# A change to a kernel

A Trainium2 kernel in Tile for eight cores. Each change is traced through the code before it is run; then its result is given, and at the end why.

## The inputs

From the reference program:

~~~python
D_MODEL = 1024
BATCH = 1
SEQ = 1024
DEPTH = 1
PLE_DIM = 256
RMS_EPS = 1e-6
RET_HEADS = 8
RET_HEAD_DIM = 64
RET_WIDTH = RET_HEADS * RET_HEAD_DIM
RET_CHUNK = 128
RET_GN_EPS = 1e-5
ROPE_BASE = 10000.0
RWKV_HEADS = 8
RWKV_HEAD_DIM = 64
RWKV_WIDTH = RWKV_HEADS * RWKV_HEAD_DIM
DECAY_LORA = 64
AAA_LORA = 64
GATE_LORA = 128
RWKV_GN_EPS = 64e-5
L2_EPS = 1e-12
PEER_HEADS = 8
PEER_N_KEYS = 128
PEER_N_EXPERTS = PEER_N_KEYS * PEER_N_KEYS
PEER_QUERY_DIM = 256
PEER_HALF = PEER_QUERY_DIM // 2
PEER_TOPK = 16
PEER_TOKEN_BLOCK = 128
RET_SIZES = (RET_WIDTH, RET_WIDTH, RET_WIDTH, RET_WIDTH)
RWKV_SIZES = (RWKV_WIDTH, RWKV_WIDTH, RWKV_WIDTH, DECAY_LORA, AAA_LORA, GATE_LORA)
GATE_SIZES = (D_MODEL, D_MODEL)
RET_COLS = sum(RET_SIZES)
RWKV_COLS = sum(RWKV_SIZES)
GATE_COLS = sum(GATE_SIZES)
IN_COLS = RET_COLS + RWKV_COLS + GATE_COLS
kernel_name = 'hybrid_retention_rwkv7_peer_block'
~~~

The reference program's inputs, by name, type and shape, before any split over the cores:

~~~text
x: bfloat16 [1, 1024, 1024]
p: bfloat16 [1, 1, 1024, 256]
g_mix: bfloat16 [1, 1024]
w_in: bfloat16 [1, 1024, 5888]
ret_gn_g: bfloat16 [1, 512]
rwkv_mu: bfloat16 [1, 1792]
rwkv_w0: bfloat16 [1, 512]
rwkv_w_up: bfloat16 [1, 64, 512]
rwkv_a0: bfloat16 [1, 512]
rwkv_a_up: bfloat16 [1, 64, 512]
rwkv_g_up: bfloat16 [1, 128, 512]
rwkv_k_k: bfloat16 [1, 512]
rwkv_k_a: bfloat16 [1, 512]
rwkv_r_k: bfloat16 [1, 8, 64]
rwkv_gn_g: bfloat16 [1, 512]
rwkv_gn_b: bfloat16 [1, 512]
w_ret_br: bfloat16 [1, 512, 1024]
w_rwkv_br: bfloat16 [1, 512, 1024]
w_o: bfloat16 [1, 1024, 1024]
g_ffn: bfloat16 [1, 1024]
w_pq: bfloat16 [1, 1024, 2048]
peer_sub_keys: bfloat16 [1, 8, 2, 128, 128]
peer_u: bfloat16 [1, 16384, 1024]
peer_v: bfloat16 [1, 16384, 1024]
g_ple: bfloat16 [1, 1024]
w_ple_gate: bfloat16 [1, 1024, 1024]
w_ple_up: bfloat16 [1, 256, 1024]
g_final: bfloat16 [1024]
~~~

## The kernel

This version passes the check below. Parts that the changes do not touch are left out, as marked.

~~~python
import numpy as np
import concourse.bass as bass
import concourse.tile as tile
from concourse import mybir
BF = mybir.dt.bfloat16
F16 = mybir.dt.float16
F32 = mybir.dt.float32
I32 = mybir.dt.int32
ACTF = mybir.ActivationFunctionType
OP = mybir.AluOpType
AX = mybir.AxisListType
GROUPS = [list(range(8))]
CORES = ("core_a", "core_b", "hbm")
DBG = None
NB = 8
NGR = 3
TB = 128 // NB
def input_shard_spec():
    c = CORES
    s2 = (None, c)
    s3 = (None, None, c)
    return {
        "p": (None, None, c, None),
        "ret_gn_g": s2, "rwkv_w0": s2, "rwkv_a0": s2, "rwkv_k_k": s2, "rwkv_k_a": s2,
        "rwkv_gn_g": s2, "rwkv_gn_b": s2,
        "rwkv_r_k": (None, c, None),
        "rwkv_w_up": s3, "rwkv_a_up": s3, "rwkv_g_up": s3,
        "peer_u": (None, c, None), "peer_v": (None, c, None),
    }
def _tables():
    t = np.arange(1024)
    inv = 10000.0 ** (-np.arange(32, dtype=np.float64) * 2.0 / 64)
# ... lines 33 to 51 left out
def kernel(tc, ins, outs):
    nc = tc.nc
    V, S, G, T = nc.vector, nc.scalar, nc.gpsimd, nc.tensor
    def dbg(name, ap, dt=None):
        if DBG is None:
            return
        d = nc.dram_tensor("dbg_" + name, list(ap.shape), ap.dtype)
        nc.sync.dma_start(out=d[...] if False else d[tuple(slice(None) for _ in ap.shape)], in_=ap)
        DBG["dbg_" + name] = 1
    pid = nc.sync.partition_id()
# ... lines 62 to 67 left out
    for blk in range(2):
# ... lines 69 to 83 left out
    iota = np.tile(np.arange(128, dtype=np.float32)[None], (128, 1))
# ... lines 85 to 87 left out
    for nme, a in [("eye", eye), ("perm", perm), ("cen", cen2), ("i64", i64), ("bd1", bd1), ("bd64", bd64),
                   ("mkar", mk_ar), ("mklo", mk_lo), ("mkret", mk_ret), ("iota", iota)]:
        offs[nme] = (o, a.shape[1])
        o += a.shape[1]
    CW = o
# ... lines 93 to 99 left out
    NCAND = len(code)
    code_np = np.tile(np.array(code, np.int32)[None], (128, 1))
    keyid_np = np.tile(np.tile(np.arange(128, dtype=np.int32), 4)[None], (128, 1))
    icd = nc.inline_tensor(np.concatenate([code_np, keyid_np], 1), name="icodes")
# ... lines 104 to 107 left out
    with ExitStack() as es:
        cp = es.enter_context(tc.tile_pool(name="consts", bufs=1))
        wp = es.enter_context(tc.tile_pool(name="weights", bufs=1))
        def sb(pool, shape, dt, name, tag=None, **kw):
            return pool.tile(shape, dt, name=name, tag=tag or name, **kw)
        x_d = ins["x"][0]
        bp_cm = tc.tile_pool(name="ph1base", bufs=1)
        bp = bp_cm.__enter__()
        xp_cm = tc.tile_pool(name="ph0", bufs=1)
        xp = xp_cm.__enter__()
        S.preload_act_table_set("natural_log_exp_and_others")
        xall = sb(xp, [128, 8, 1024], BF, "xall")
        xv = x_d.rearrange("(i p) d -> p i d", p=128)
        gmix = sb(xp, [128, 1024], BF, "gmix")
        nc.sync.dma_start(out=xall[:, 0:1, :], in_=xv[:, 0:1, :])
        nc.sync.dma_start(out=gmix[:], in_=ins["g_mix"][0:1, :].broadcast_to([128, 1024]))
        nc.sync.dma_start(out=xall[:, 1:3, :], in_=xv[:, 1:3, :])
        c16 = sb(cp, [128, CW], F16, "c16")
        nc.sync.dma_start(out=c16[:], in_=c16d[:, :])
        nc.sync.dma_start(out=xall[:, 3:5, :], in_=xv[:, 3:5, :])
        nc.sync.dma_start(out=xall[:, 5:8, :], in_=xv[:, 5:8, :])
        C = {n: c16[:, a:a + w] for n, (a, w) in offs.items()}
        w6 = sb(bp, [128, 8, 704], BF, "w6")
        wi = ins["w_in"][0].rearrange("(k p) c -> p k c", p=128)
        nc.sync.dma_start(out=w6[:, :, 0:256], in_=wi[:, :, 3584:3840])
        for j, base in enumerate([2048, 2560, 3072, 0, 512, 1024, 1536]):
            nc.sync.dma_start(out=w6[:, :, 256 + 64 * j:320 + 64 * j], in_=wi[:, :, bass.ds(pid * 64 + base, 64)])
        lora = sb(bp, [128, 128], BF, "lora")
        nc.sync.dma_start(out=lora[0:64, 0:64], in_=ins["rwkv_w_up"][0])
        nc.sync.dma_start(out=lora[64:128, 0:64], in_=ins["rwkv_a_up"][0])
        nc.sync.dma_start(out=lora[:, 64:128], in_=ins["rwkv_g_up"][0])
        smk = sb(bp, [128, 512], F16, "smk")
        nc.sync.dma_start(out=smk[:], in_=smd[:, :])
        cbf = sb(cp, [128, 192], BF, "cbf")
        nc.sync.dma_start(out=cbf[:], in_=cbfd[:, :])
        eyeb = cbf[:, 0:128]
        i64b = cbf[:, 128:192]
        tab = sb(bp, [128, 2, 1024], F16, "tab")
        tabv = tabs[:, :].rearrange("(hh p) t -> p hh t", p=128)
        nc.sync.dma_start(out=tab[:], in_=tabv[:, bass.ds(pid * 2, 2), :])
        gct = sb(bp, [64, 1], F32, "gct")
        nc.sync.dma_start(out=gct[:], in_=gcs[bass.ds(pid * 64, 64), :])
        x_own = sb(cp, [128, 1024], BF, "x_own")
        nc.sync.dma_start(out=x_own[:], in_=x_d[bass.ds(pid * 128, 128), :])
        ic = sb(cp, [128, NCAND + 512], I32, "ic")
        nc.sync.dma_start(out=ic[:], in_=icd[:, :])
        epst = sb(cp, [128, 8], F32, "epst")
        for j, vv in enumerate([1e-6, 1e-5, 64e-5, 0.5 * np.log(2.0 ** 17), 1.0]):
            G.memset(epst[:, j:j + 1], float(vv))
        prm = sb(cp, [128, 16], BF, "prm")
        G.memset(prm[:], 0.0)
        def col(j, lo, src):
            n = src.shape[0]
            G.dma_start(out=prm[lo:lo + n, j:j + 1], in_=src.unsqueeze(1))
        mu = ins["rwkv_mu"][0]
        pidg = nc.gpsimd.partition_id()
        col(0, 0, mu[1536:1664])
        col(1, 0, mu[1664:1792])
        for hf in (0, 64):
            for j, base in enumerate([0, 512, 1024]):
                col(2 + j, hf, mu[bass.ds(pidg * 64 + base, 64)])
            for j, nme in enumerate(["rwkv_w0", "rwkv_a0", "rwkv_k_k", "rwkv_k_a", "rwkv_gn_g", "rwkv_gn_b"]):
                col(5 + j, hf, ins[nme][0])
            col(11, hf, ins["rwkv_r_k"][0, 0])
        col(12, 0, ins["ret_gn_g"][0])
        pf = sb(cp, [128, 32], F32, "pf")
        V.tensor_copy(out=pf[:, 0:16], in_=prm[:])
        V.tensor_scalar(pf[:, 16:21], pf[:, 0:5], -1.0, 1.0, OP.mult, OP.add)
        V.tensor_scalar(pf[:, 21:23], pf[:, 5:7], 0.5, None, OP.mult)
        V.tensor_scalar(pf[:, 23:24], pf[:, 7:8], -1.0, None, OP.mult)
        V.tensor_scalar(pf[:, 24:25], pf[:, 8:9], 0.5, None, OP.mult)
        V.tensor_scalar(pf[:, 25:26], pf[:, 8:9], -0.5, 1.0, OP.mult, OP.add)
        V.tensor_scalar(pf[:, 26:27], pf[:, 12:13], 0.5, None, OP.mult)
        wbr = sb(wp, [128, 8, 1024], BF, "wbr", tag="wbr")
        nc.sync.dma_start(out=wbr[0:64], in_=ins["w_ret_br"][0].rearrange("(r p) c -> p r c", p=64))
        nc.sync.dma_start(out=wbr[64:128], in_=ins["w_rwkv_br"][0].rearrange("(r p) c -> p r c", p=64))
        wo = sb(wp, [128, 8, 1024], BF, "wo", tag="wo")
        nc.sync.dma_start(out=wo[:], in_=ins["w_o"][0].rearrange("(k p) c -> p k c", p=128))
        uT = sb(wp, [128, 8, 2048], BF, "uT")
        kT = sb(wp, [128, 16, 128], BF, "kT")
        hT = sb(bp, [128, 8, 1024], F16, "hT")
        hTo = sb(cp, [128, 8, 128], F16, "hTo", tag="osb", bufs=2)
        psp = es.enter_context(tc.tile_pool(name="ps", bufs=1, space=bass.MemoryType.PSUM))
        def PG(shape, dt=F32, name="g"):
            return psp.tile(shape, dt, name=name, tag="g", bufs=6)
        def PXT(shape, name="X"):
            return psp.tile(shape, F32, name=name, tag="X", bufs=2)
        def order(later, earlier):
            tc.add_manual_dep(later.ins, earlier.ins.name, mybir.DependencyInfo(mybir.DependencyClass.NoSync, mybir.DependencyReason.DATA), reason="act table order")
        def rms_h(src, dst, gt, name, n_eps=0, dma=None):
            junk = sb(cp, [128, 1024], F16, name + "j", tag="rmsj", bufs=1)
            ss = sb(cp, [128, 2], F32, name + "s", tag="rmss", bufs=4)
            S.activation(out=junk[:], in_=src, func=ACTF.Square, accum_out=ss[:, 0:1])
            S.activation(out=ss[:, 1:2], in_=ss[:, 0:1], func=ACTF.Ln, bias=epst[:, 0:1], scale=1.0 / 1024)
            S.activation(out=ss[:, 1:2], in_=ss[:, 1:2], func=ACTF.Exp, scale=-0.5)
            V.scalar_tensor_tensor(dst, src, ss[:, 1:2], gt, OP.mult, OP.mult)
        def transpose8(src, dst, dt, ident, evac):
            pt = PG([128, 8, 128], dt, "tp")
            for k in range(8):
                T.transpose(pt[:, k, :], src[:, k * 128:(k + 1) * 128], ident)
            evac(dst, pt[:])
        def acopy(o_, i_):
            S.copy(out=o_, in_=i_)
        def vcopy(o_, i_):
            V.tensor_copy(out=o_, in_=i_)
        def h_tile(src, dst, i, evac):
            h_ = sb(xp, [128, 1024], F16, f"h{i}", tag="htok", bufs=2)
            rms_h(src, h_[:], gmix[:], f"h{i}")
            transpose8(h_, dst, F16, C["eye"], evac)
        for i in range(8):
            h_tile(xall[:, i, :], hT[:, :, i * 128:(i + 1) * 128], i, acopy if i % 3 == 2 else vcopy)
        dbg("hT", hT[:])
        h_tile(x_own[:], hTo[:], "own", acopy)
        xp_cm.__exit__(None, None, None)
        xp_cm = tc.tile_pool(name="ph1", bufs=1, reuse_waits="tile")
        xp = xp_cm.__enter__()
        def proj(dst, c0, m, n0, n1):
            for k in range(8):
                T.matmul(dst, lhsT=w6[:, k, c0:c0 + m], rhs=hT[:, k, n0:n1], start=(k == 0), stop=(k == 7))
        def W(shape, dt, name, tag=None, bufs=1):
            return xp.tile(shape, dt, name=name, tag=tag or name, bufs=bufs)
        wlal = W([128, 1024], F16, "wlal")
# ... lines 230 to 249 left out
        rkv = []
        zcol = W([128, 1], F16, "zcol")
        G.memset(zcol[:], 0.0)
        pb = PG([128, 8], name="pb")
        bnd = W([128, 4], F32, "bnd")
        for j in range(3):
            for hf in range(2):
                for k in range(8):
                    T.matmul(pb[hf * 64:hf * 64 + 64, j:j + 1], lhsT=w6[:, k, 256 + 64 * j:320 + 64 * j],
                             rhs=(hT[:, k, 511:512] if hf else zcol[:]), start=(k == 0), stop=(k == 7))
        vcopy(bnd[:, 0:3], pb[:, 0:3])
        for j in range(3):
            pz = PG([128, 512], name="pz2")
            for hf in range(2):
                proj(pz[hf * 64:hf * 64 + 64, :], 256 + 64 * j, 64, hf * 512, (hf + 1) * 512)
            z1 = W([128, 512], F32, f"rkv{j}")
            S.activation(out=z1[:], in_=pz[:], func=ACTF.Copy, scale=pf[:, 18 + j:19 + j])
            V.scalar_tensor_tensor(z1[:, 1:512], pz[:, 0:511], pf[:, 2 + j:3 + j], z1[:, 1:512], OP.mult, OP.add)
            V.scalar_tensor_tensor(z1[:, 0:1], bnd[:, j:j + 1], pf[:, 2 + j:3 + j], z1[:, 0:1], OP.mult, OP.add)
            rkv.append(z1)
# ... lines 270 to 272 left out
        for hf in range(2):
            T.matmul(plw[hf * 64:hf * 64 + 64, :], lhsT=lora[0:64, 0:64], rhs=wlal[0:64, hf * 512:(hf + 1) * 512], start=True, stop=True)
        pla = PG([128, 512], name="pla")
        for hf in range(2):
            T.matmul(pla[hf * 64:hf * 64 + 64, :], lhsT=lora[64:128, 0:64], rhs=wlal[64:128, hf * 512:(hf + 1) * 512], start=True, stop=True)
        lw = W([128, 512], F32, "lw")
        S.activation(out=lw[:], in_=plw[:], func=ACTF.Tanh, scale=0.5, bias=pf[:, 21:22])
# ... lines 280 to 284 left out
        for hf in range(2):
# ... lines 286 to 296 left out
        order(S.activation(out=Ep[:], in_=cum[:], func=ACTF.Exp), pl_)
        S.activation(out=Em[:], in_=cum[:], func=ACTF.Exp, scale=-1.0)
        V.tensor_tensor(Ex[:], cum[:], lw[:], OP.subtract)
        S.activation(out=Ex[:], in_=Ex[:], func=ACTF.Exp)
# ... lines 301 to 303 left out
        S.activation(out=sq[:], in_=kx[:], func=ACTF.Square)
# ... lines 305 to 308 left out
        S.activation(out=rs[:], in_=rs[:], func=ACTF.Ln, scale=float(2.0 ** 17))
        e_kk = S.activation(out=rs[:], in_=rs[:], func=ACTF.Exp, scale=-0.5, bias=epst[:, 3:4])
        V.tensor_tensor(kx[:], kx[:], rs[:], OP.mult)
        AR = W([128, 8, 2, 64], BF, "AR")
# ... lines 313 to 337 left out
        H = [slice(0, 64), slice(64, 128)]
        def mm(out_, l, r, start, stop=True):
            T.matmul(out_, lhsT=l, rhs=r, start=start, stop=stop, skip_group_check=True)
        btv = bt[:].rearrange("p (c t) -> p c t", t=64)
# ... lines 342 to 346 left out
        for nme, src, ident, dst in [("v", vbv, C["cen"], Vt), ("b", btv, i64b, Bt), ("k", ktv, i64b, Kt)]:
# ... lines 348 to 352 left out
        NTR = W([128, 8, 128], F16, "NTR")
        AKR = W([128, 8, 128], F16, "AKR")
        for nme, src, dst in [("b", btv, NTR), ("k", ktv, AKR)]:
# ... lines 356 to 364 left out
        for hf in range(2):
# ... lines 366 to 368 left out
        NT = W([128, 8, 64], F16, "NT", tag="NT", bufs=2)
        V.tensor_copy(out=NT[:], in_=NTR[:, :, 0:64])
        PX = [PXT([128, 4, 128], name=f"PX{g}") for g in range(2)]
# ... lines 372 to 406 left out
        for hf in range(2):
# ... lines 408 to 410 left out
        V.tensor_copy(out=Mt[:], in_=pm[:])
        for hf in range(2):
# ... lines 413 to 416 left out
        P_ = W([128, 8, 64], F16, "P_")
        G.memset(P_[:], 0.0)
        pst = PG([128, 8, 64], name="pst")
        for hf in range(2):
# ... lines 421 to 428 left out
        py = PG([128, 8, 64], name="py")
        for hf in range(2):
# ... lines 431 to 438 left out
        for hf in range(2):
# ... lines 440 to 454 left out
        for hf in range(2):
# ... lines 456 to 465 left out
        for src, ident, dst in [(vr, C["cen"], Vr), (Kr, C["i64"], Kk)]:
# ... lines 467 to 483 left out
        for c in range(7):
            V.tensor_tensor(Sf[:, c + 1, :], Sf[:, c, :], pkv[:, c, :], OP.add)
            V.tensor_scalar(Sf[:, c + 1, :], Sf[:, c + 1, :], gct[:, 0:1], None, OP.mult)
        vcopy(Sb[:], Sf[:, 0:8, :])
        thg = sb(cp, [128, 2048], F16, "thg")
        for n in range(8):
            pg = PG([128, 256], name="pg")
            wg = sb(xp, [128, 8, 256], BF, f"wg{n}", tag="wg", bufs=2)
            nc.sync.dma_start(out=wg[:], in_=wi[:, :, 3840 + n * 256:3840 + (n + 1) * 256])
            for k in range(8):
                T.matmul(pg[:], lhsT=hTo[:, k, :], rhs=wg[:, k, :], start=(k == 0), stop=(k == 7))
            t_g = S.activation(out=thg[:, n * 256:(n + 1) * 256], in_=pg[:], func=ACTF.Tanh, scale=0.5)
            order(t_g, e_kk)
        p_own = sb(xp, [128, 256], BF, "p_own")
        nc.sync.dma_start(out=p_own[:], in_=ins["p"][0, 0])
        wup = sb(xp, [128, 2, 1024], BF, "wup", tag="wg", bufs=2)
        nc.sync.dma_start(out=wup[:], in_=ins["w_ple_up"][0].rearrange("(k p) c -> p k c", p=128))
        pT = sb(xp, [128, 2, 128], BF, "pT")
        pt = PG([128, 2, 128], BF, "ptp")
        for k in range(2):
            T.transpose(pt[:, k, :], p_own[:, k * 128:(k + 1) * 128], eyeb)
        vcopy(pT[:], pt[:])
        pup = sb(cp, [128, 1024], F16, "pup")
        for n in range(2):
            pg = PG([128, 512], name="pg")
            for k in range(2):
                T.matmul(pg[:], lhsT=pT[:, k, :], rhs=wup[:, k, n * 512:(n + 1) * 512], start=(k == 0), stop=(k == 1))
            S.activation(out=pup[:, n * 512:(n + 1) * 512], in_=pg[:], func=ACTF.Copy, scale=0.5)
        pl2 = S.preload_act_table_set("natural_log_exp_and_others")
        order(pl2, t_g)
        order(pl2, t_gr)
        pyf = py[:].rearrange("p c t -> p (c t)")
        sqy = W([128, 512], F16, "sqy", tag="sqk")
        yw = W([128, 512], F32, "yw", tag="Em")
        S.activation(out=sqy[:], in_=pyf, func=ACTF.Square)
        pvv = PG([128, 512], name="pvv")
        T.matmul(pvv[:], lhsT=C["bd64"], rhs=sqy[:], start=True, stop=True)
        order(S.activation(out=rs[:], in_=pvv[:], func=ACTF.Ln, bias=epst[:, 2:3]), pl2)
        S.activation(out=rs[:], in_=rs[:], func=ACTF.Exp, scale=-0.5)
        V.tensor_tensor(yw[:], pyf, rs[:], OP.mult)
        V.scalar_tensor_tensor(yw[:], yw[:], pf[:, 9:10], bon[:], OP.mult, OP.add)
        for hf in range(2):
# ... lines 526 to 528 left out
        for hf in range(2):
# ... lines 530 to 538 left out
            T.matmul(pvo[:], lhsT=C["bd64"][0:64, 0:64], rhs=sqo[:, sl], start=True, stop=True)
            order(S.activation(out=rso[:, sl], in_=pvo[:], func=ACTF.Ln, bias=epst[0:64, 1:2]), pl2)
            S.activation(out=rso[:, sl], in_=rso[:, sl], func=ACTF.Exp, scale=-0.5)
            V.tensor_tensor(rso[:, sl], po[:], rso[:, sl], OP.mult)
            V.tensor_tensor(yv[0:64, sl], rso[:, sl], sgr[:, sl], OP.mult)
        dbg("yall", y_all[:])
        ud = ins["peer_u"][0].rearrange("(b p) d -> b p d", p=128)
        for b2 in range(8):
            un = sb(xp, [128, 2, 1024], BF, f"un{b2}", tag="wg", bufs=2)
            nc.sync.dma_start(out=un[:], in_=ud[2 * b2:2 * b2 + 2].rearrange("b p d -> p b d"))
            for b in (2 * b2, 2 * b2 + 1):
                transpose8(un[:, b % 2], uT[:, :, b * 128:(b + 1) * 128], BF, eyeb, vcopy if b % 2 else acopy)
        kn = sb(xp, [128, 16, 128], BF, "kn", tag="wg", bufs=2)
        nc.sync.dma_start(out=kn[:], in_=ins["peer_sub_keys"][0].rearrange("h c k d -> k (h c) d"))
        for half in range(2):
            transpose8(kn[:, half * 8:half * 8 + 8, :].rearrange("p a b -> p (a b)"), kT[:, half * 8:half * 8 + 8, :], BF, eyeb, acopy)
        xp_cm.__exit__(None, None, None)
        bp_cm.__exit__(None, None, None)
        def a2a(dst, src, pat=None, kind="rearrange", n=1):
            with tc.collective(replica_groups=GROUPS, shared_outs=[dst], sems=1) as cc:
                (recv,) = cc.sems
                inc = cc.remote_dma_broadcast_einops(dst, src, remote_sem=recv, **{kind: pat})
                cc.wait_inc(recv, inc, acquire=[dst])
        yr = sb(cp, [128, 8, 128], F16, "yr", tag="osb", bufs=2)
        a2a(yr[:], y_all[:], "R p S f -> S p R f")
        dbg("yr", yr[:])
        ph = es.enter_context(tc.tile_pool(name="ph2", bufs=1, reuse_waits="tile"))
        def Z(shape, dt, name, tag=None, bufs=1):
            return ph.tile(shape, dt, name=name, tag=tag or name, bufs=bufs)
        wpqv = Z([128, 16, 1024], BF, "wpq", tag="wpqA")
        wpq = wpqv[:].rearrange("p a b -> p (a b)").rearrange("p (k c) -> p k c", k=8)
        nc.sync.dma_start(out=wpq, in_=ins["w_pq"][0].rearrange("(k p) c -> p k c", p=128))
        Vw = Z([128, 16, 1024], BF, "Vw")
        nc.sync.dma_start(out=Vw[:], in_=ins["peer_v"][0].rearrange("(b p) d -> p b d", p=128))
        gffn = Z([128, 1024], BF, "gffn")
        nc.sync.dma_start(out=gffn[:], in_=ins["g_ffn"][0:1, :].broadcast_to([128, 1024]))
        gple = Z([128, 1024], BF, "gple")
        nc.sync.dma_start(out=gple[:], in_=ins["g_ple"][0:1, :].broadcast_to([128, 1024]))
        m1 = Z([128, 1024], F32, "m1", tag="grecv", bufs=NGR)
        mg = Z([128, 1024], F16, "mg")
        for n in range(2):
            sl = slice(n * 512, (n + 1) * 512)
            pr = PG([128, 512], name="pbr")
            for r in range(8):
                T.matmul(pr[:], lhsT=yr[0:64, r, :], rhs=wbr[0:64, r, sl], start=(r == 0), stop=(r == 7))
            pw = PG([128, 512], name="pbw")
            for r in range(8):
                T.matmul(pw[:], lhsT=yr[64:128, r, :], rhs=wbr[64:128, r, sl], start=(r == 0), stop=(r == 7))
            V.scalar_tensor_tensor(m1[:, sl], thg[:, n * 512:(n + 1) * 512], 1.0, pr[:], OP.add, OP.mult)
            m2 = Z([128, 512], F32, "m2", tag="ga", bufs=2)
            V.scalar_tensor_tensor(m2[:], thg[:, 1024 + n * 512:1024 + (n + 1) * 512], 1.0, pw[:], OP.add, OP.mult)
            V.tensor_tensor(mg[:, sl], m1[:, sl], m2[:], OP.add)
        mT = Z([128, 8, 128], F16, "mT", tag="h2o")
        transpose8(mg, mT[:], F16, C["eye"], acopy)
        x1 = Z([128, 1024], F32, "x1")
        for n in range(2):
# ... lines 595 to 615 left out
        for g in range(4):
            ps_ = PG([128, 4, 128], name="psS")
            for j in range(4):
                T.matmul(ps_[:, j, :], lhsT=qT[:, g * 4 + j, :], rhs=kT[:, g * 4 + j, :], start=True, stop=True)
            V.scalar_tensor_tensor(scl[g // 2][:, (g % 2) * 4:(g % 2) * 4 + 4, :].rearrange("p a b -> p (a b)").bitcast(I32),
                                   ps_[:].rearrange("p a b -> p (a b)").bitcast(I32), -128, ic[:, NCAND:NCAND + 512],
                                   OP.bitwise_and, OP.bitwise_or)
        dbg("sc", scl[0][:])
        gfin = Z([128, 1024], BF, "gfin", tag="gffn")
        nc.sync.dma_start(out=gfin[:], in_=ins["g_final"][:].unsqueeze(0).broadcast_to([128, 1024]))
        wpl = sb(wp, [128, 8, 1024], BF, "wpl", tag="wo")
        nc.sync.dma_start(out=wpl[:], in_=ins["w_ple_gate"][0].rearrange("(k p) c -> p k c", p=128))
        act = Z([128, 16, 1024], F16, "act", tag="wpqA")
        def mm1(blk):
            for n in range(2):
                pa = PG([128, 4, 128], name="pact")
                for k in range(8):
                    T.matmul(pa[:], lhsT=uT[:, k, blk * 128:(blk + 1) * 128], rhs=h2a[:, n * 4:n * 4 + 4, k, :], start=(k == 0), stop=(k == 7))
                S.activation(out=act[:, blk, n * 512:(n + 1) * 512], in_=pa[:].rearrange("p a b -> p (a b)"), func=ACTF.Gelu_apprx_tanh)
        grs = {}
        def gbuild(b):
            gsend = Z([128, 8, 16, TB], F16, f"gs{b}", tag="gsend", bufs=2)
            for q4 in range(TB // 4):
                pg = PG([128, 4, 128], name="pgd")
                for j in range(4):
                    t_ = b * TB + q4 * 4 + j
                    oh1 = Z([128, 128], F16, f"oa{t_}", tag="oh1", bufs=4)
                    oh2 = Z([128, 128], F16, f"ob{t_}", tag="oh2", bufs=4)
                    V.tensor_scalar(oh1[:], C["iota"], selT[:, 0, t_:t_ + 1], selT[:, 2, t_:t_ + 1], OP.is_equal, OP.mult)
                    V.tensor_scalar(oh2[:], C["iota"], selT[:, 1, t_:t_ + 1], None, OP.is_equal)
                    mm(pg[:, j, :], oh2[:], oh1[:], start=True)
                acopy(gsend[:, :, :, q4 * 4:q4 * 4 + 4].rearrange("p c b t -> p (c b) t"), pg[:].rearrange("p t x -> p x t"))
            grecv = Z([128, 8, 16, TB], F16, f"gr{b}", tag="grecv", bufs=NGR)
            a2a(grecv[:].rearrange("p c b t -> p c (b t)"), gsend[:].rearrange("p c b t -> p c (b t)"), "R p S f -> S p R f")
            grs[b] = grecv
        def mm2(b):
            grecv = grs[b]
            ga = Z([128, 16, 8, TB], F16, f"ga{b}", tag="ga", bufs=2)
            for r in range(8):
                V.tensor_tensor(ga[:, :, r, :], act[:, :, r * 128 + b * TB:r * 128 + (b + 1) * TB],
                                grecv[:, r, :, :], OP.mult)
            osb = sb(cp, [128, 1024], F16, f"os{b}", tag="osb", bufs=2)
            for n in range(2):
                po2 = PXT([128, 512], name="po2")
                for blk in range(16):
                    T.matmul(po2[:], lhsT=ga[:, blk, :, :].rearrange("p r t -> p (r t)"), rhs=Vw[:, blk, n * 512:(n + 1) * 512], start=(blk == 0), stop=(blk == 15))
                acopy(osb[:, n * 512:(n + 1) * 512], po2[:])
            a2a(rcv[b * TB:(b + 1) * TB, :, :], osb[:], "R (S t) d -> S t R d")
        for blk in range(12):
            mm1(blk)
        top = Z([128, 8, 2, 16], F32, "top")
        for hc in range(16):
            h_, c_ = divmod(hc, 2)
            tmp = Z([128, 128], F32, f"mr{hc}", tag="mr", bufs=2)
            V.max(out=top[:, h_, c_, 0:8], in_=scl[hc // 8][:, hc % 8, :])
# ... lines 671 to 673 left out
        idi = Z([128, 256], I32, "idi")
        V.tensor_scalar(idi[:], topf.bitcast(I32), 127, None, OP.bitwise_and)
        idf = Z([128, 8, 2, 16], F16, "idf")
        G.tensor_copy(out=idf[:].rearrange("p h c k -> p (h c k)"), in_=idi[:])
# ... lines 678 to 684 left out
        V.scalar_tensor_tensor(cand[:].bitcast(I32), cand[:].bitcast(I32), -256,
                               ic[:, 0:NCAND].unsqueeze(1).broadcast_to([128, 8, NCAND]), OP.bitwise_and, OP.bitwise_or)
        best = Z([128, 8, 16], F32, "best")
        for h_ in range(8):
            tmp = Z([128, NCAND], F32, f"mc{h_}", tag="mc", bufs=2)
            V.max(out=best[:, h_, 0:8], in_=cand[:, h_, :])
            V.match_replace(out=tmp[:], in_to_replace=best[:, h_, 0:8], in_values=cand[:, h_, :], imm_value=-3.0e38)
            V.max(out=best[:, h_, 8:16], in_=tmp[:])
        bestf = best[:].rearrange("p h k -> p (h k)")
        ab = Z([128, 2, 128], I32, "ab")
        V.tensor_scalar(ab[:, 0, :], bestf.bitcast(I32), 4, 15, OP.logical_shift_right, OP.bitwise_and)
        V.tensor_scalar(ab[:, 1, :], bestf.bitcast(I32), 15, None, OP.bitwise_and)
        abf = Z([128, 2, 128], F16, "abf")
        V.tensor_copy(out=abf[:], in_=ab[:])
        ge = Z([128, 8, 16], F32, "ge")
        V.tensor_tensor(ge[:], best[:], best[:, :, 0:1].broadcast_to([128, 8, 16]), OP.subtract)
        S.activation(out=ge[:], in_=ge[:], func=ACTF.Exp)
        gs = Z([128, 8], F32, "gs")
        V.tensor_reduce(gs[:], ge[:], AX.X, OP.add)
        V.reciprocal(out=gs[:], in_=gs[:])
        sel = Z([128, 3, 128], F16, "sel")
        V.tensor_tensor(sel[:, 2, :].rearrange("p (h k) -> p h k", k=16), ge[:], gs[:].unsqueeze(2).broadcast_to([128, 8, 16]), OP.mult)
        for c_ in range(2):
            eq = Z([128, 128, 16], F16, f"eq{c_}", tag="ga", bufs=2)
            V.tensor_tensor(eq[:], abf[:, c_, :].unsqueeze(2).broadcast_to([128, 128, 16]),
                            C["iota"][:, 0:16].unsqueeze(1).broadcast_to([128, 128, 16]), OP.is_equal)
            eq4 = eq[:].rearrange("p (h k) a -> p h k a", k=16)
            (G if c_ == 0 else V).tensor_tensor(eq4, eq4, idf[:, :, c_, :].unsqueeze(2).broadcast_to([128, 8, 16, 16]), OP.mult)
            with nc.allow_low_precision(reason="exact small integers"):
                V.tensor_reduce(sel[:, c_, :], eq[:], AX.X, OP.add)
        dbg("sel", sel[:])
        pse = PG([128, 3, 128], F16, "pse")
        for j in range(3):
            T.transpose(pse[:, j, :], sel[:, j, :], C["eye"])
        selT = Z([128, 3, 128], F32, "selT")
        vcopy(selT[:], pse[:])
        for b in range(4):
            gbuild(b)
            mm1(12 + b)
        rcv = sb(wp, [128, 8, 1024], F16, "rcv", tag="uT")
        for b in range(NB):
            mm2(b)
            if b + 4 < NB:
                gbuild(b + 4)
        x2 = x1
        for n in range(2):
            sl = slice(n * 512, (n + 1) * 512)
            px = PXT([128, 512], name="px2")
            for r in range(8):
                T.matmul(px[:], lhsT=C["eye"], rhs=rcv[:, r, sl], start=(r == 0), stop=(r == 7))
            V.tensor_tensor(x2[:, sl], px[:], x1[:, sl], OP.add)
        dbg("x2", x2[:])
        h3 = Z([128, 1024], F16, "h3", tag="h2")
        rms_h(x2[:], h3[:], gple[:], "h3")
        h3T = Z([128, 8, 128], F16, "h3T", tag="h2o")
        transpose8(h3, h3T[:], F16, C["eye"], acopy)
        for n in range(2):
            sl = slice(n * 512, (n + 1) * 512)
            pz = PXT([128, 512], name="pzz")
            for k in range(8):
                T.matmul(pz[:], lhsT=h3T[:, k, :], rhs=wpl[:, k, sl], start=(k == 0), stop=(k == 7))
            th = Z([128, 512], F32, "thp", tag="ga", bufs=2)
            S.activation(out=th[:], in_=pz[:], func=ACTF.Tanh, scale=0.5)
            V.scalar_tensor_tensor(th[:], th[:], 1.0, pup[:, sl], OP.add, OP.mult)
            V.tensor_tensor(x2[:, sl], x2[:, sl], th[:], OP.add)
        of = Z([128, 1024], BF, "of", tag="mg")
        rms_h(x2[:], of[:], gfin[:], "of")
        oall = sb(wp, [128, 8, 1024], BF, "oall", tag="wbr")
        a2a(oall[:], of[:], "R p f -> S p R f", kind="repeat")
        nc.sync.dma_start(out=outs[0][0].rearrange("(r p) d -> p r d", p=128), in_=oall[:])
SEGS = [(0, 1, 16), (1, 1, 8), (2, 2, 5), (4, 4, 3), (8, 8, 1)]
~~~

## The check

Each version is built for the chip and then run in the instruction-level simulator with its race detector on. The run must end, and the outputs must be finite and agree with the reference within bounds. A version can fail by a data race, a semaphore race, a deadlock, NaN or inf, wrong values, a read of memory that it has not written, or a refusal by the build. The simulator fills memory that was never written with NaN and refuses most reads of bytes that still belong to an earlier tile. Tile gives a tile its slot at its first write; tiles of one tag take their slots in the order in which the code first writes them, while other ready work may be reordered; a deadlock over slots is found when the kernel is built.

## Change 1, to the kernel above

~~~diff
--- before.py
+++ after.py
@@ -13,7 +13,7 @@
 CORES = ("core_a", "core_b", "hbm")
 DBG = None
 NB = 8
-NGR = 3
+NGR = 6
 TB = 128 // NB
 def input_shard_spec():
     c = CORES
@@ -116,20 +116,32 @@
         xp_cm = tc.tile_pool(name="ph0", bufs=1)
         xp = xp_cm.__enter__()
         S.preload_act_table_set("natural_log_exp_and_others")
-        xall = sb(xp, [128, 8, 1024], BF, "xall")
-        xv = x_d.rearrange("(i p) d -> p i d", p=128)
+        epst = sb(cp, [128, 8], F32, "epst")
+        for j, vv in enumerate([1e-6, 1e-5, 64e-5, 0.5 * np.log(2.0 ** 17), 1.0]):
+            G.memset(epst[:, j:j + 1], float(vv))
+        x_own = sb(cp, [128, 1024], BF, "x_own")
+        nc.sync.dma_start(out=x_own[:], in_=x_d[bass.ds(pid * 128, 128), :])
         gmix = sb(xp, [128, 1024], BF, "gmix")
-        nc.sync.dma_start(out=xall[:, 0:1, :], in_=xv[:, 0:1, :])
         nc.sync.dma_start(out=gmix[:], in_=ins["g_mix"][0:1, :].broadcast_to([128, 1024]))
-        nc.sync.dma_start(out=xall[:, 1:3, :], in_=xv[:, 1:3, :])
         c16 = sb(cp, [128, CW], F16, "c16")
         nc.sync.dma_start(out=c16[:], in_=c16d[:, :])
-        nc.sync.dma_start(out=xall[:, 3:5, :], in_=xv[:, 3:5, :])
-        nc.sync.dma_start(out=xall[:, 5:8, :], in_=xv[:, 5:8, :])
         C = {n: c16[:, a:a + w] for n, (a, w) in offs.items()}
         w6 = sb(bp, [128, 8, 704], BF, "w6")
         wi = ins["w_in"][0].rearrange("(k p) c -> p k c", p=128)
         nc.sync.dma_start(out=w6[:, :, 0:256], in_=wi[:, :, 3584:3840])
+        prow = sb(cp, [16, 128], BF, "prow")
+        G.memset(prow[:], 0.0)
+        pidg = nc.gpsimd.partition_id()
+        mu = ins["rwkv_mu"][0]
+        G.dma_start(out=prow[0:2, :], in_=mu[1536:1792].rearrange("(r c) -> r c", c=128))
+        mur = mu[0:1536].rearrange("(j c) -> j c", c=512)
+        for hf in (0, 64):
+            G.dma_start(out=prow[2:5, hf:hf + 64], in_=mur[:, bass.ds(pidg * 64, 64)])
+        pr_names = ["rwkv_w0", "rwkv_a0", "rwkv_k_k", "rwkv_k_a", "rwkv_gn_g", "rwkv_gn_b"]
+        for j, nme in enumerate(pr_names):
+            G.dma_start(out=prow[5 + j:6 + j, :].rearrange("o (h c) -> o h c", h=2), in_=ins[nme][0:1, :].unsqueeze(1).broadcast_to([1, 2, 64]))
+        G.dma_start(out=prow[11:12, :].rearrange("o (h c) -> o h c", h=2), in_=ins["rwkv_r_k"][0].unsqueeze(1).broadcast_to([1, 2, 64]))
+        G.dma_start(out=prow[12:13, 0:64], in_=ins["ret_gn_g"][0:1, :])
         for j, base in enumerate([2048, 2560, 3072, 0, 512, 1024, 1536]):
             nc.sync.dma_start(out=w6[:, :, 256 + 64 * j:320 + 64 * j], in_=wi[:, :, bass.ds(pid * 64 + base, 64)])
         lora = sb(bp, [128, 128], BF, "lora")
@@ -147,46 +159,13 @@
         nc.sync.dma_start(out=tab[:], in_=tabv[:, bass.ds(pid * 2, 2), :])
         gct = sb(bp, [64, 1], F32, "gct")
         nc.sync.dma_start(out=gct[:], in_=gcs[bass.ds(pid * 64, 64), :])
-        x_own = sb(cp, [128, 1024], BF, "x_own")
-        nc.sync.dma_start(out=x_own[:], in_=x_d[bass.ds(pid * 128, 128), :])
         ic = sb(cp, [128, NCAND + 512], I32, "ic")
-        nc.sync.dma_start(out=ic[:], in_=icd[:, :])
-        epst = sb(cp, [128, 8], F32, "epst")
-        for j, vv in enumerate([1e-6, 1e-5, 64e-5, 0.5 * np.log(2.0 ** 17), 1.0]):
-            G.memset(epst[:, j:j + 1], float(vv))
-        prm = sb(cp, [128, 16], BF, "prm")
-        G.memset(prm[:], 0.0)
-        def col(j, lo, src):
-            n = src.shape[0]
-            G.dma_start(out=prm[lo:lo + n, j:j + 1], in_=src.unsqueeze(1))
-        mu = ins["rwkv_mu"][0]
-        pidg = nc.gpsimd.partition_id()
-        col(0, 0, mu[1536:1664])
-        col(1, 0, mu[1664:1792])
-        for hf in (0, 64):
-            for j, base in enumerate([0, 512, 1024]):
-                col(2 + j, hf, mu[bass.ds(pidg * 64 + base, 64)])
-            for j, nme in enumerate(["rwkv_w0", "rwkv_a0", "rwkv_k_k", "rwkv_k_a", "rwkv_gn_g", "rwkv_gn_b"]):
-                col(5 + j, hf, ins[nme][0])
-            col(11, hf, ins["rwkv_r_k"][0, 0])
-        col(12, 0, ins["ret_gn_g"][0])
-        pf = sb(cp, [128, 32], F32, "pf")
-        V.tensor_copy(out=pf[:, 0:16], in_=prm[:])
-        V.tensor_scalar(pf[:, 16:21], pf[:, 0:5], -1.0, 1.0, OP.mult, OP.add)
-        V.tensor_scalar(pf[:, 21:23], pf[:, 5:7], 0.5, None, OP.mult)
-        V.tensor_scalar(pf[:, 23:24], pf[:, 7:8], -1.0, None, OP.mult)
-        V.tensor_scalar(pf[:, 24:25], pf[:, 8:9], 0.5, None, OP.mult)
-        V.tensor_scalar(pf[:, 25:26], pf[:, 8:9], -0.5, 1.0, OP.mult, OP.add)
-        V.tensor_scalar(pf[:, 26:27], pf[:, 12:13], 0.5, None, OP.mult)
         wbr = sb(wp, [128, 8, 1024], BF, "wbr", tag="wbr")
-        nc.sync.dma_start(out=wbr[0:64], in_=ins["w_ret_br"][0].rearrange("(r p) c -> p r c", p=64))
-        nc.sync.dma_start(out=wbr[64:128], in_=ins["w_rwkv_br"][0].rearrange("(r p) c -> p r c", p=64))
         wo = sb(wp, [128, 8, 1024], BF, "wo", tag="wo")
-        nc.sync.dma_start(out=wo[:], in_=ins["w_o"][0].rearrange("(k p) c -> p k c", p=128))
         uT = sb(wp, [128, 8, 2048], BF, "uT")
         kT = sb(wp, [128, 16, 128], BF, "kT")
-        hT = sb(bp, [128, 8, 1024], F16, "hT")
-        hTo = sb(cp, [128, 8, 128], F16, "hTo", tag="osb", bufs=2)
+        hTh = [sb(bp, [128, 8, 4, 128], F16, f"hT{i}") for i in range(2)]
+        hTo = sb(cp, [128, 8, 128], F16, "hTo")
         psp = es.enter_context(tc.tile_pool(name="ps", bufs=1, space=bass.MemoryType.PSUM))
         def PG(shape, dt=F32, name="g"):
             return psp.tile(shape, dt, name=name, tag="g", bufs=6)
@@ -214,16 +193,40 @@
             h_ = sb(xp, [128, 1024], F16, f"h{i}", tag="htok", bufs=2)
             rms_h(src, h_[:], gmix[:], f"h{i}")
             transpose8(h_, dst, F16, C["eye"], evac)
-        for i in range(8):
-            h_tile(xall[:, i, :], hT[:, :, i * 128:(i + 1) * 128], i, acopy if i % 3 == 2 else vcopy)
-        dbg("hT", hT[:])
         h_tile(x_own[:], hTo[:], "own", acopy)
+        with tc.collective(replica_groups=GROUPS, shared_outs=[hTh[0][:], hTh[1][:]], sems=2) as cc:
+            for i in range(2):
+                dst = hTh[i][:].rearrange("p r k t -> p r (k t)")
+                inc = cc.remote_dma_broadcast_einops(dst, hTo[:, i * 4:i * 4 + 4, :].rearrange("p k t -> p (k t)"), remote_sem=cc.sems[i], repeat="R p f -> S p R f")
+            for i in range(2):
+                cc.wait_inc(cc.sems[i], inc, acquire=[hTh[i][:]])
+        pf = sb(cp, [128, 32], F32, "pf")
+        ppf = PG([128, 16], BF, "ppf")
+        T.transpose(ppf[:], prow[:], eyeb[0:16, 0:16])
+        V.tensor_copy(out=pf[:, 0:16], in_=ppf[:])
+        V.tensor_scalar(pf[:, 16:21], pf[:, 0:5], -1.0, 1.0, OP.mult, OP.add)
+        V.tensor_scalar(pf[:, 21:23], pf[:, 5:7], 0.5, None, OP.mult)
+        V.tensor_scalar(pf[:, 23:24], pf[:, 7:8], -1.0, None, OP.mult)
+        V.tensor_scalar(pf[:, 24:25], pf[:, 8:9], 0.5, None, OP.mult)
+        V.tensor_scalar(pf[:, 25:26], pf[:, 8:9], -0.5, 1.0, OP.mult, OP.add)
+        V.tensor_scalar(pf[:, 26:27], pf[:, 12:13], 0.5, None, OP.mult)
+        G.tensor_copy(out=wbr[0:1, 0, 0:1], in_=hTh[1][0:1, 7, 3, 0:1])
+        bulk = []
+        def bload(out_, in_):
+            d = nc.sync.dma_start(out=out_, in_=in_)
+            if bulk:
+                order(d, bulk[-1])
+            bulk.append(d)
+        bload(wbr[0:64], ins["w_ret_br"][0].rearrange("(r p) c -> p r c", p=64))
+        bload(ic[:], icd[:, :])
+        bload(wbr[64:128], ins["w_rwkv_br"][0].rearrange("(r p) c -> p r c", p=64))
+        bload(wo[:], ins["w_o"][0].rearrange("(k p) c -> p k c", p=128))
         xp_cm.__exit__(None, None, None)
         xp_cm = tc.tile_pool(name="ph1", bufs=1, reuse_waits="tile")
         xp = xp_cm.__enter__()
         def proj(dst, c0, m, n0, n1):
             for k in range(8):
-                T.matmul(dst, lhsT=w6[:, k, c0:c0 + m], rhs=hT[:, k, n0:n1], start=(k == 0), stop=(k == 7))
+                T.matmul(dst, lhsT=w6[:, k, c0:c0 + m], rhs=hTh[k // 4][:, n0 // 128:n1 // 128, k % 4, :], start=(k == 0), stop=(k == 7))
         def W(shape, dt, name, tag=None, bufs=1):
             return xp.tile(shape, dt, name=name, tag=tag or name, bufs=bufs)
         wlal = W([128, 1024], F16, "wlal")
@@ -256,7 +259,7 @@
             for hf in range(2):
                 for k in range(8):
                     T.matmul(pb[hf * 64:hf * 64 + 64, j:j + 1], lhsT=w6[:, k, 256 + 64 * j:320 + 64 * j],
-                             rhs=(hT[:, k, 511:512] if hf else zcol[:]), start=(k == 0), stop=(k == 7))
+                             rhs=(hTh[k // 4][:, 3, k % 4, 127:128] if hf else zcol[:]), start=(k == 0), stop=(k == 7))
         vcopy(bnd[:, 0:3], pb[:, 0:3])
         for j in range(3):
             pz = PG([128, 512], name="pz2")
@@ -488,16 +491,16 @@
         thg = sb(cp, [128, 2048], F16, "thg")
         for n in range(8):
             pg = PG([128, 256], name="pg")
-            wg = sb(xp, [128, 8, 256], BF, f"wg{n}", tag="wg", bufs=2)
-            nc.sync.dma_start(out=wg[:], in_=wi[:, :, 3840 + n * 256:3840 + (n + 1) * 256])
+            wg = sb(xp, [128, 8, 256], BF, f"wg{n}", tag="wg", bufs=3)
+            bload(wg[:], wi[:, :, 3840 + n * 256:3840 + (n + 1) * 256])
             for k in range(8):
                 T.matmul(pg[:], lhsT=hTo[:, k, :], rhs=wg[:, k, :], start=(k == 0), stop=(k == 7))
             t_g = S.activation(out=thg[:, n * 256:(n + 1) * 256], in_=pg[:], func=ACTF.Tanh, scale=0.5)
             order(t_g, e_kk)
         p_own = sb(xp, [128, 256], BF, "p_own")
-        nc.sync.dma_start(out=p_own[:], in_=ins["p"][0, 0])
-        wup = sb(xp, [128, 2, 1024], BF, "wup", tag="wg", bufs=2)
-        nc.sync.dma_start(out=wup[:], in_=ins["w_ple_up"][0].rearrange("(k p) c -> p k c", p=128))
+        bload(p_own[:], ins["p"][0, 0])
+        wup = sb(xp, [128, 2, 1024], BF, "wup", tag="wg", bufs=3)
+        bload(wup[:], ins["w_ple_up"][0].rearrange("(k p) c -> p k c", p=128))
         pT = sb(xp, [128, 2, 128], BF, "pT")
         pt = PG([128, 2, 128], BF, "ptp")
         for k in range(2):
@@ -509,6 +512,16 @@
             for k in range(2):
                 T.matmul(pg[:], lhsT=pT[:, k, :], rhs=wup[:, k, n * 512:(n + 1) * 512], start=(k == 0), stop=(k == 1))
             S.activation(out=pup[:, n * 512:(n + 1) * 512], in_=pg[:], func=ACTF.Copy, scale=0.5)
+        ud = ins["peer_u"][0].rearrange("(b p) d -> b p d", p=128)
+        for b2 in range(8):
+            un = sb(xp, [128, 2, 1024], BF, f"un{b2}", tag="wg", bufs=3)
+            bload(un[:], ud[2 * b2:2 * b2 + 2].rearrange("b p d -> p b d"))
+            for b in (2 * b2, 2 * b2 + 1):
+                transpose8(un[:, b % 2], uT[:, :, b * 128:(b + 1) * 128], BF, eyeb, vcopy if b % 2 else acopy)
+        kn = sb(xp, [128, 16, 128], BF, "kn", tag="wg", bufs=3)
+        bload(kn[:], ins["peer_sub_keys"][0].rearrange("h c k d -> k (h c) d"))
+        for half in range(2):
+            transpose8(kn[:, half * 8:half * 8 + 8, :].rearrange("p a b -> p (a b)"), kT[:, half * 8:half * 8 + 8, :], BF, eyeb, acopy)
         pl2 = S.preload_act_table_set("natural_log_exp_and_others")
         order(pl2, t_g)
         order(pl2, t_gr)
@@ -542,16 +555,6 @@
             V.tensor_tensor(rso[:, sl], po[:], rso[:, sl], OP.mult)
             V.tensor_tensor(yv[0:64, sl], rso[:, sl], sgr[:, sl], OP.mult)
         dbg("yall", y_all[:])
-        ud = ins["peer_u"][0].rearrange("(b p) d -> b p d", p=128)
-        for b2 in range(8):
-            un = sb(xp, [128, 2, 1024], BF, f"un{b2}", tag="wg", bufs=2)
-            nc.sync.dma_start(out=un[:], in_=ud[2 * b2:2 * b2 + 2].rearrange("b p d -> p b d"))
-            for b in (2 * b2, 2 * b2 + 1):
-                transpose8(un[:, b % 2], uT[:, :, b * 128:(b + 1) * 128], BF, eyeb, vcopy if b % 2 else acopy)
-        kn = sb(xp, [128, 16, 128], BF, "kn", tag="wg", bufs=2)
-        nc.sync.dma_start(out=kn[:], in_=ins["peer_sub_keys"][0].rearrange("h c k d -> k (h c) d"))
-        for half in range(2):
-            transpose8(kn[:, half * 8:half * 8 + 8, :].rearrange("p a b -> p (a b)"), kT[:, half * 8:half * 8 + 8, :], BF, eyeb, acopy)
         xp_cm.__exit__(None, None, None)
         bp_cm.__exit__(None, None, None)
         def a2a(dst, src, pat=None, kind="rearrange", n=1):
@@ -567,9 +570,9 @@
             return ph.tile(shape, dt, name=name, tag=tag or name, bufs=bufs)
         wpqv = Z([128, 16, 1024], BF, "wpq", tag="wpqA")
         wpq = wpqv[:].rearrange("p a b -> p (a b)").rearrange("p (k c) -> p k c", k=8)
-        nc.sync.dma_start(out=wpq, in_=ins["w_pq"][0].rearrange("(k p) c -> p k c", p=128))
+        bload(wpq, ins["w_pq"][0].rearrange("(k p) c -> p k c", p=128))
         Vw = Z([128, 16, 1024], BF, "Vw")
-        nc.sync.dma_start(out=Vw[:], in_=ins["peer_v"][0].rearrange("(b p) d -> p b d", p=128))
+        bload(Vw[:], ins["peer_v"][0].rearrange("(b p) d -> p b d", p=128))
         gffn = Z([128, 1024], BF, "gffn")
         nc.sync.dma_start(out=gffn[:], in_=ins["g_ffn"][0:1, :].broadcast_to([128, 1024]))
         gple = Z([128, 1024], BF, "gple")
@@ -585,7 +588,7 @@
             for r in range(8):
                 T.matmul(pw[:], lhsT=yr[64:128, r, :], rhs=wbr[64:128, r, sl], start=(r == 0), stop=(r == 7))
             V.scalar_tensor_tensor(m1[:, sl], thg[:, n * 512:(n + 1) * 512], 1.0, pr[:], OP.add, OP.mult)
-            m2 = Z([128, 512], F32, "m2", tag="ga", bufs=2)
+            m2 = Z([128, 512], F32, f"m2{n}", tag="grecv", bufs=NGR)
             V.scalar_tensor_tensor(m2[:], thg[:, 1024 + n * 512:1024 + (n + 1) * 512], 1.0, pw[:], OP.add, OP.mult)
             V.tensor_tensor(mg[:, sl], m1[:, sl], m2[:], OP.add)
         mT = Z([128, 8, 128], F16, "mT", tag="h2o")
@@ -650,15 +653,12 @@
             grs[b] = grecv
         def mm2(b):
             grecv = grs[b]
-            ga = Z([128, 16, 8, TB], F16, f"ga{b}", tag="ga", bufs=2)
-            for r in range(8):
-                V.tensor_tensor(ga[:, :, r, :], act[:, :, r * 128 + b * TB:r * 128 + (b + 1) * TB],
-                                grecv[:, r, :, :], OP.mult)
+            V.tensor_tensor(grecv[:], act[:].rearrange("p c (r q t) -> p r c q t", r=8, q=NB)[:, :, :, b, :], grecv[:], OP.mult)
             osb = sb(cp, [128, 1024], F16, f"os{b}", tag="osb", bufs=2)
             for n in range(2):
                 po2 = PXT([128, 512], name="po2")
                 for blk in range(16):
-                    T.matmul(po2[:], lhsT=ga[:, blk, :, :].rearrange("p r t -> p (r t)"), rhs=Vw[:, blk, n * 512:(n + 1) * 512], start=(blk == 0), stop=(blk == 15))
+                    T.matmul(po2[:], lhsT=grecv[:, :, blk, :], rhs=Vw[:, blk, n * 512:(n + 1) * 512], start=(blk == 0), stop=(blk == 15))
                 acopy(osb[:, n * 512:(n + 1) * 512], po2[:])
             a2a(rcv[b * TB:(b + 1) * TB, :, :], osb[:], "R (S t) d -> S t R d")
         for blk in range(12):
@@ -705,7 +705,7 @@
         sel = Z([128, 3, 128], F16, "sel")
         V.tensor_tensor(sel[:, 2, :].rearrange("p (h k) -> p h k", k=16), ge[:], gs[:].unsqueeze(2).broadcast_to([128, 8, 16]), OP.mult)
         for c_ in range(2):
-            eq = Z([128, 128, 16], F16, f"eq{c_}", tag="ga", bufs=2)
+            eq = Z([128, 128, 16], F16, f"eq{c_}", tag="grecv", bufs=NGR)
             V.tensor_tensor(eq[:], abf[:, c_, :].unsqueeze(2).broadcast_to([128, 128, 16]),
                             C["iota"][:, 0:16].unsqueeze(1).broadcast_to([128, 128, 16]), OP.is_equal)
             eq4 = eq[:].rearrange("p (h k) a -> p h k a", k=16)
@@ -718,14 +718,15 @@
             T.transpose(pse[:, j, :], sel[:, j, :], C["eye"])
         selT = Z([128, 3, 128], F32, "selT")
         vcopy(selT[:], pse[:])
-        for b in range(4):
+        for b in range(NGR):
             gbuild(b)
-            mm1(12 + b)
+            if b < 4:
+                mm1(12 + b)
         rcv = sb(wp, [128, 8, 1024], F16, "rcv", tag="uT")
         for b in range(NB):
             mm2(b)
-            if b + 4 < NB:
-                gbuild(b + 4)
+            if b + NGR < NB:
+                gbuild(b + NGR)
         x2 = x1
         for n in range(2):
             sl = slice(n * 512, (n + 1) * 512)
@@ -743,7 +744,7 @@
             pz = PXT([128, 512], name="pzz")
             for k in range(8):
                 T.matmul(pz[:], lhsT=h3T[:, k, :], rhs=wpl[:, k, sl], start=(k == 0), stop=(k == 7))
-            th = Z([128, 512], F32, "thp", tag="ga", bufs=2)
+            th = Z([128, 512], F32, f"thp{n}", tag="grecv", bufs=NGR)
             S.activation(out=th[:], in_=pz[:], func=ACTF.Tanh, scale=0.5)
             V.scalar_tensor_tensor(th[:], th[:], 1.0, pup[:, sl], OP.add, OP.mult)
             V.tensor_tensor(x2[:, sl], x2[:, sl], th[:], OP.add)
~~~

### Trace

1. Diff in order.
 - `NGR` goes from 3 to 6 (tag `grecv`).
 - `xall` goes. `epst` and `x_own` move up. `prm` with its column DMAs is replaced by `prow` [16,128] and row DMAs.
 - `ic`, `wbr` and `wo` loads and the `pf` arithmetic move down.
 - `hT` becomes `hTh[0..1]`, each [128,8,4,128] F16. `hTo` leaves tag `osb`.
 - The nine local `h_tile` calls become one plus a two-semaphore broadcast. `ppf` takes a `g` bank. A GpSimd copy touches one `wbr` element. `bload` chains bulk DMAs.
 - `proj` and `pb` take new `rhs` indices. Tag `wg` gets 3 buffers. The `un`/`kn` block moves before `pl2`.
 - `m2`, `eq`, `thp` move from `ga` to `grecv`. `mm2` multiplies in place.
 - The gbuild/mm2 loops use `NGR`.

2. Early reads. `h_tile(x_own[:], hTo[:], "own", acopy)` reads `epst[:, 0:1]`, `gmix`, `x_own` and `C["eye"]`. `epst` is memset and `x_own`, `gmix`, `c16` are DMA-loaded, all earlier in the text. `cbf` is loaded before `ppf` reads `eyeb`. Nothing here is read before its writer.

3. Does `prow` carry the same parameters as `prm`? `G.memset(prow[:], 0.0)` covers all 16×128 elements.
 - `mu[1536:1792]` as (2,128) gives rows 0 and 1, matching columns 0 and 1.
 - `mur` is (3,512); `mur[:, bass.ds(pidg * 64, 64)]` is (3,64), element base `j*512 + pid*64`, written at columns 0 and 64 of rows 2–4. The old bases were 0, 512, 1024.
 - Rows 5–10 take (1,64) inputs viewed (1,1,64), broadcast to (1,2,64), so both halves are filled. Row 11 is `ins["rwkv_r_k"][0]`, (1,64) after sharding, treated likewise.
 - Row 12 takes 64 elements; its other half stays zero.

4. `T.transpose(ppf[:], prow[:], eyeb[0:16, 0:16])`: stationary is 16 rows by 128 columns, moving is 16×16, output [128,16] BF. The Trainium skill's PSUM page says a 2-byte transpose writes slots in pairs as words; 16 is even at unit step from a bank start, so each element lands where named. Reading bf16 PSUM on VectorE is allowed. `ppf[p,j] = prow[j,p]`, which is the old `prm[p,j]`; the `pf` arithmetic is unchanged and stands before its printed readers.

5. The broadcast. Source `hTo[:, i*4:i*4+4, :]` flattens to [128,512]; destination `p r (k t)` is [128,8,512]. With `"R p f -> S p R f"`, `hTh[i][p, r, k, t]` is core r's `hTo[p, 4i+k, t]`, token `r*128+t`. The final `oall` uses the same pattern and reads `r` as the token block, so rank order agrees with `pid * 128`.
 - Is one `inc` used for two waits a fault? After the first loop `inc` belongs to i=1, but both calls are the same kind of broadcast over the same eight cores, so both counts are equal. Each transfer has its own semaphore, `cc.sems[0]` and `cc.sems[1]`, so neither can satisfy the other's wait. `acquire=[hTh[i][:]]` names the matching tile.
 - Could a peer write `hTh` early? Both tiles are in `shared_outs`, and nothing local writes those tiles before.
 - Is `hTo` overwritten while it is sent? It now has its own tag and one writer, so no.

6. `proj` for hf=1: n0=512, n1=1024 gives blocks 4:8, `rhs` [128,4,128], 512 columns into one bank. For k=0..3 it uses `hTh[0]`, k%4 = k; for k=5, `hTh[1]` at 1, which holds global k=5. The boundary column 511 is block 3, t=127, as written. The hidden lines around 230–249 and 456–483 presumably call `proj` too; a direct use of `hT` there cannot be seen. The destination is 2-D and `rhs` 3-D; the element count is the same and the order is (block, t).

7. Gate copy. `G.tensor_copy(out=wbr[0:1, 0, 0:1], in_=hTh[1][0:1, 7, 3, 0:1])`: both operands are SBUF, F16 to BF. Then `bload(wbr[0:64], …)` overwrites that element, a tracked write-after-write. `wbr[64:128]` does not overlap it. No value survives from the copy.

8. `bload` order against slots. The chain is wbr, ic, wbr, wo, wg0–7, p_own, wup, un0–7, kn, wpq, Vw: the text's order. wg3 needs wg0 released by its eight matmuls on `hTo`; un0 needs an earlier `wg` tile released; wpq needs ph1 tiles released. Each of those consumers stands earlier in the text than the waiting load, and none waits for a later link. Is there a cycle through `order(t_g, e_kk)`? `e_kk` precedes and needs no bulk load. No cycle.

9. Moved `un` block and PSUM tag `g`. `py` stays live over it, holding one of six banks. Eighteen transpose tiles (16 + 2) are written after the `pup` tiles and evacuated by `acopy`/`vcopy`, which need nothing from `pvv`. The passing order already pushes eight `pg`, one `ptp` and two `pg` past the live `py`, so the allocator picks free slots instead of waiting for `py`. `ud` is defined in the moved block; `uT` and `kT` are written before `mm1` and the score matmuls.

10. Tag `grecv`, six slots of 4096 bytes (8·16·16·2). First-write order: m1, m2_0, m2_1, qT, eq0, eq1, gr0, gr1…gr5, gr6, gr7, thp0, thp1. gr0 needs a released slot, and m1 is dead after `mg`; gr4 and gr5 need eq0 and eq1, dead after the reductions into `sel`. gr6 is written by `gbuild(6)` after `mm2(0)` in the text; gr7 after `mm2(1)`; thp0 needs gr2, released by `mm2(2)`. Each release precedes its successor. `mm2(0)` writes `rcv` in `uT`'s slot; `uT`'s last reader is `mm1(15)` at b=3, before that. For b=4 and 5 `if b < 4` skips, so blocks 12–15 run once each.

11. In-place multiply. `act` viewed `p r c q t` with r=8, q=8, t=16, at q=b, gives [128,8,16,16], column `r*128 + b*16 + t`, the old index. `grecv` is [128,8,16,16] (r, c, t). Three free dims on VectorE: the `eq4` multiply with the stride-0 `idf` operand already has three unmergeable ones at c_=1. Input and output are identical in address, element for element, and `tensor_tensor` has no 2-port mode, per the Trainium skill's VectorE page, so no half-offset overlap arises. Both inputs start at partition 0.

12. `lhsT=grecv[:, :, blk, :]` is [128,8,16], 128 columns in order (r t), r step 256 elements; the output partition is `r*16+t`, as before, so `"R (S t) d -> S t R d"` still splits it. Partitions come from dim 0 alone, which suits the TensorE operand. Whether the builder insists on a 2-D stationary shape is not stated; the moving operand is accepted as 3-D in `mm1`. Can a peer's next remote write hit the slot during these matmuls? The slot's next tile is in `shared_outs` and follows this tile's release, which counts the DVE write and the PE reads.

13. Space. ph1 grows by one `wg` slot (4096); the constants by `hTo` (2048) and about 224 for `prow` less `prm`. ph2 gains 12288 and loses 8192. About 6 KiB in either phase. The matrices that set the width of `c16`, and `h2a`, `scl`, `qT` and many ph1 tiles lie in left-out lines, so the total cannot be formed; this stays an open risk.

14. Weighing. No step ended in a fault. The riskiest new access is the in-place product on remotely written `grecv`, closed by `a2a(grecv[:]…` with its `acquire=[dst]` and by slot release before gr6. Remaining doubts are space and operand-shape checks of the builder. The forecast is a pass, with a build refusal the next likeliest.

Verdict before the run: it passes the check (chance of passing: 77 in 100).

### Result

The version was refused by the build.

~~~text
AssertionError: matmul: the stationary operand (lhsT) lowers to [[2048, 128], [256, 8], [1, 16]], which must be a [K, M] pattern with exactly one free dimension (got 3 dims including the partition dim); slice or rearrange lhsT so its free dims merge (the compiler back end: "RHS AP can only have one free dimension")
~~~

## Trying a fix

The message prints the stationary pattern of `lhsT=grecv[:, :, blk, :]` in `mm2`: 128 partitions of row step 2048, then `r` as [256, 8] and `t` as [1, 16]. `grecv` is stored (r, c, t), so `r` steps 16·16 = 256 while a `t` run covers 16; the two cannot merge. Step 12 left open whether this is accepted. The change multiplied in place, whereas the old `ga`, stored (c, r, t), merged to 128 contiguous columns. The repair has to store the product in that order outside `grecv`. A new `ga` tag would cost space. Tag `wbr` idles between the last `mm1` and `oall`; its 8·1024·2 = 16384 bytes hold four products of 4096, and all six `grecv` slots stay. No other printed stationary operand has this slip.

~~~diff
--- before.py
+++ after.py
@@ -654,10 +654,11 @@
         def mm2(b):
             grecv = grs[b]
-            V.tensor_tensor(grecv[:], act[:].rearrange("p c (r q t) -> p r c q t", r=8, q=NB)[:, :, :, b, :], grecv[:], OP.mult)
+            ga = gaw[:, b % 4, :, :, :]
+            V.tensor_tensor(ga.rearrange("p c r t -> p r c t"), act[:].rearrange("p c (r q t) -> p r c q t", r=8, q=NB)[:, :, :, b, :], grecv[:], OP.mult)
             osb = sb(cp, [128, 1024], F16, f"os{b}", tag="osb", bufs=2)
             for n in range(2):
                 po2 = PXT([128, 512], name="po2")
                 for blk in range(16):
-                    T.matmul(po2[:], lhsT=grecv[:, :, blk, :], rhs=Vw[:, blk, n * 512:(n + 1) * 512], start=(blk == 0), stop=(blk == 15))
+                    T.matmul(po2[:], lhsT=ga[:, blk, :, :].rearrange("p r t -> p (r t)"), rhs=Vw[:, blk, n * 512:(n + 1) * 512], start=(blk == 0), stop=(blk == 15))
                 acopy(osb[:, n * 512:(n + 1) * 512], po2[:])
             a2a(rcv[b * TB:(b + 1) * TB, :, :], osb[:], "R (S t) d -> S t R d")
@@ -723,4 +724,5 @@
             if b < 4:
                 mm1(12 + b)
+        gaw = sb(wp, [128, 4, 16, 8, TB], F16, "gaw", tag="wbr")
         rcv = sb(wp, [128, 8, 1024], F16, "rcv", tag="uT")
         for b in range(NB):
~~~

For each `blk`, `r` steps 16 and `t` steps 1, so the stationary operand merges to 128 columns. First writes of tag `wbr` run `wbr`, `h2a`, `gaw`, `oall`, and each predecessor's readers stand earlier, so no slot cycle arises. Product 4 waits for the matmuls on product 0. The new tile adds no bytes. What remains is the space total, not yet shown by the build, and a race or slot fault that the refusal hid. Chance of passing: 77 in 100.

The patched version was refused by the build.

~~~text
ValueError: Not enough space for pool "ph2" with 122.40625 kb per partition, max_allocated=0 in MemoryType.SB. There was 118.59375 kb per partition left
Pool allocated at kernel.py:568
~~~

### A second try, on top of the first

The first cause holds: the stationary refusal is gone, and a space fault it hid now shows. `ph2` needs 122.40625 KiB against 118.59375 left, 3.8125 KiB or 3904 bytes short. `gaw` adds nothing there, being in `wbr`'s slot of `wp`. The change set it off: `NGR` 6 adds 3·4096 = 12288 bytes in `ph2`, tag `ga` gave back 8192, and `cp` grew by `hTo`'s 2048 and by 224 for `prow`. Step 13 left that total open. At least 3904 bytes must move. `thg`, 2048·2 = 4096 bytes in `cp`, is last read in the printed code when `m2` is formed, before `x1` is requested. `x1` takes 1024·4 = 4096 bytes, so that slot holds it exactly. This leaves six `grecv` slots and `hTo`'s own tag.

~~~diff
--- before.py
+++ after.py
@@ -594,5 +594,5 @@
         mT = Z([128, 8, 128], F16, "mT", tag="h2o")
         transpose8(mg, mT[:], F16, C["eye"], acopy)
-        x1 = Z([128, 1024], F32, "x1")
+        x1 = sb(cp, [128, 1024], F32, "x1", tag="thg")
         for n in range(2):
             sl = slice(n * 512, (n + 1) * 512)
~~~

`ph2` falls by 4096 bytes to 118.40625 KiB, 192 bytes under the limit, and `cp` does not grow. `x1` is first written from a product of `mg`, which already depends on every printed read of `thg`, so its slot wait closes no cycle. Left-out lines are unlikely to name tag `thg` or `x1` again. A further pool shortage, or a race in the broadcast or in `gaw` that no simulation has yet tested, is what remains. Chance of passing: 77 in 100.

The patched version passed the check.

The run confirms that both build refusals are gone; the version was not run on a chip. The patch cures the fault for the check. It gives up the in-place multiply and keeps six `grecv` slots. "At least 3904 bytes must move" is too strong: setting `NGR` to 5 would also drop 4096 bytes from `ph2`, at the price of one slot. The first try's "has to store the product in that order outside `grecv`" is also too strong: it is one way that passed, and no run shows it to be the only one. That left-out lines do not reuse tag `thg` was a guess, and that `x1` is first written from a product of `mg` rests on left-out lines too.

## Why change 1 failed

The deciding rule comes from the build's first message: the stationary operand of a plain matmul (no `perf_mode=DoubleRow`) may have exactly one free dimension, so two dims like `r` and `t` here pass only where the outer step equals the inner step times its count. Before the change, `ga` held the product as (c, r, t), and `.rearrange("p r t -> p (r t)")` merged its dims.

The second rule is a sum. A pool has to fit in the bytes per partition that the pools open beside it leave. Change 1 adds 12288 − 8192 + 2048 + 224 = 6368 bytes over `ph2` and `cp`; with 3904 lacking, the kernel before it had 2464 to spare.

On a chip. The build refuses this version, so no program exists and nothing reaches a chip.

The trace in hindsight. Step 12 visited the place and let it go. It computed "r step 256 elements" and then wrote: "Whether the builder insists on a 2-D stationary shape is not stated; the moving operand is accepted as 3-D in `mm1`." The `mm1` operand is `rhs`, which says nothing about `lhsT`. The removed `.rearrange` on `ga` was the clue; the new line has no such merge.

Step 12 also says the slot's next tile is in `shared_outs`. That holds for the slots of gr0 and gr1, which gr6 and gr7 take; after gr7 the tag has only the locally written `thp` tiles.

Step 13 summed the growth rightly at about 6 KiB and called the total an open risk. The second run showed that risk to be real. Step 14 ranked a pass above two named doubts, and both came true.

To carry over. When a change gives `matmul` a new or differently sliced `lhsT`, write out each free dim's step and count and check that they merge into one. A multi-dim `rhs` elsewhere is no evidence for the stationary side. When a change adds slots or tiles, sum the growth in bytes over all pools open at once, as a risk of its own: a first refusal can hide a pool that does not fit.
